# A change to a kernel

A Trainium2 kernel in raw Bass. Each change is traced through the code before it is run; then its result is given, and at the end why.

## The inputs

From the reference program:

~~~python
D_MODEL = 1024
BATCH = 1
SEQ = 512
DEPTH = 1
DEC_BATCH = 1
DEC_SEQ = 32
PAST_LEN = 128
CHUNK = 64
WINDOW = 128
WIN_CHUNKS = WINDOW // CHUNK
BAND = (WIN_CHUNKS + 1) * CHUNK
D_MIX = D_MODEL
HEAD_DIM = 64
N_HEADS = 8
N_KV_HEADS = 2
GQA_GROUP = N_HEADS // N_KV_HEADS
D_ATTN = N_HEADS * HEAD_DIM
D_KV = N_KV_HEADS * HEAD_DIM
D_CONV = D_MIX - D_ATTN
CONV_WIDTH = 3
D_FF = 2816
D_PLE = 256
RMS_EPS = 1e-6
ATTN_SCALE = HEAD_DIM ** -0.5
Q_END = D_ATTN
K_END = Q_END + D_KV
V_END = K_END + D_KV
B_END = V_END + D_CONV
C_END = B_END + D_CONV
D_IN = C_END + D_CONV
kernel_name = 'hymba_swa_sink_shortconv_macaron_ple_step'
_drawn_inputs = setup_inputs
def setup_inputs(seed: int = 0) -> dict:
    key = jax.random.key(seed)
    ks = iter(jax.random.split(key, 40))
    nrm = lambda shape, scale=1.0: jax.random.normal(next(ks), shape, jnp.float32) * scale
    gain = lambda dim: 1.0 + nrm((DEPTH, dim), 0.01)
    return {
        'x_prompt': nrm((BATCH, SEQ, D_MODEL)),
        'x_sample': nrm((DEC_BATCH, DEC_SEQ, D_MODEL)),
        'cache_attn_k': nrm((DEPTH, DEC_BATCH, WINDOW, N_KV_HEADS, HEAD_DIM)),
        'cache_attn_v': nrm((DEPTH, DEC_BATCH, WINDOW, N_KV_HEADS, HEAD_DIM)),
        'cache_conv': nrm((DEPTH, DEC_BATCH, CONV_WIDTH - 1, D_CONV)),
        'p_prompt': nrm((DEPTH, BATCH, SEQ, D_PLE)),
        'p_sample': nrm((DEPTH, DEC_BATCH, DEC_SEQ, D_PLE)),
        'norm_ffn1_pre': gain(D_MODEL),
        'w_ffn1_gate_up': nrm((DEPTH, D_MODEL, 2 * D_FF), D_MODEL ** -0.5),
        'w_ffn1_down': nrm((DEPTH, D_FF, D_MODEL), D_FF ** -0.5),
        'norm_ffn1_post': gain(D_MODEL),
        'norm_mix_pre': gain(D_MODEL),
        'w_in': nrm((DEPTH, D_MODEL, D_IN), D_MODEL ** -0.5),
        'conv_w': nrm((DEPTH, CONV_WIDTH, D_CONV), CONV_WIDTH ** -0.5),
        'attn_sinks': nrm((DEPTH, N_HEADS), 0.5),
        'norm_attn_out': gain(D_ATTN),
        'norm_conv_out': gain(D_CONV),
        'w_out': nrm((DEPTH, D_MIX, D_MODEL), D_MIX ** -0.5),
        'norm_mix_post': gain(D_MODEL),
        'norm_ffn2_pre': gain(D_MODEL),
        'w_ffn2_gate_up': nrm((DEPTH, D_MODEL, 2 * D_FF), D_MODEL ** -0.5),
        'w_ffn2_down': nrm((DEPTH, D_FF, D_MODEL), D_FF ** -0.5),
        'norm_ffn2_post': gain(D_MODEL),
        'norm_ple_pre': gain(D_MODEL),
        'w_ple_gate': nrm((DEPTH, D_MODEL, D_MODEL), D_MODEL ** -0.5),
        'w_ple_proj': nrm((DEPTH, D_PLE, D_MODEL), D_PLE ** -0.5),
        'norm_ple_post': gain(D_MODEL),
    }
def setup_inputs(seed=0):
    import zlib
    import numpy as np
    out = dict(_drawn_inputs(seed))
    spreads = {}
    factors = {'norm_ffn1_pre': 5.996,
     'norm_ffn1_post': 8.0,
     'norm_mix_pre': 3.765,
     'attn_sinks': 64.0,
     'norm_attn_out': 198.06,
     'norm_conv_out': 198.196,
     'norm_mix_post': 46.658,
     'norm_ffn2_pre': 197.291,
     'norm_ffn2_post': 200.0,
     'norm_ple_pre': 171.639,
     'norm_ple_post': 200.0,
     'cache_conv': 4.669}
    for name, (base, spread) in spreads.items():
        noise = np.random.default_rng([zlib.crc32(name.encode()), seed]).standard_normal(out[name].shape)
        drawn = base * np.exp(spread * noise) if base else spread * noise
        out[name] = __import__('jax').numpy.asarray(drawn.astype(out[name].dtype))
    for name, factor in factors.items():
        out[name] = (out[name] * factor).astype(out[name].dtype)
    return out
~~~

## The kernel

This version passes the check below. Parts that the changes do not touch are left out, as marked.

~~~python
from contextlib import ExitStack
import concourse.bass as bass
from concourse import mybir
F32 = mybir.dt.float32
F32R = mybir.dt.float32r
ALU = mybir.AluOpType
ACT = mybir.ActivationFunctionType
AX_X = mybir.AxisListType.X
P = 128
SLOTS = 4
MAXK = 11
A, B = 0, 1
def encoder_layer(nc, t):
    SEQ, D = t["x_prompt"].shape[1:]
    DEC = t["x_sample"].shape[1]
    T = SEQ + DEC
    HT = T // 2
    KD = D // P
    FF = t["w_ffn1_down"].shape[1]
    KF = FF // P
    WINDOW = t["cache_attn_k"].shape[2]
    KP = t["p_prompt"].shape[3] // P
    DA = t["norm_attn_out"].shape[1]
    KA = DA // P
    CHUNK, DH = 64, 64
    SCALE = DH ** -0.5
# ... lines 27 to 29 left out
    XT = SEQ // P + 1
# ... lines 31 to 47 left out
    UP_GROUPS, DOWN_GROUPS = KF // 2, KD // 2
# ... lines 49 to 59 left out
    SQ0 = {"start": 0, "down1": 16, "mix": 48, "out": 64, "down2": 96, "ple": 128}
    Y0 = {"down1": 0, "out": 2 * KD, "down2": 4 * KD}
    PAIR0 = {"up1": 0, "up2": 2 * KF, "ple": 4 * KF}
    HALF0 = {"down1": 0, "down2": KD}
    SUM0 = {"start": 0, "down1": 2, "mix": 6, "out": 10, "down2": 14, "ple": 18}
    SUMMED = [8, 16, 30, 38, 40, 48, 52, 56, 60, 64, 76, 84, 88, 96, 110, 118, 120, 128, 140, 144]
# ... lines 66 to 70 left out
    with ctx:
        def sb(name, shape, dt=F32):
            return ctx.enter_context(nc.sbuf_tensor(name, shape, dt))
        def sem(name):
            return ctx.enter_context(nc.semaphore(name))
        def overlay(shapes):
            with ExitStack() as o:
                return [o.enter_context(nc.sbuf_tensor(n, s, d)) for n, s, d in shapes]
        r = sb("r", [P, KD, T])
        x_hi = sb("x_hi", [P, KD, T], F32R)
        y_down, = overlay([("y_down", [P, KD, T], F32)])
        x_lo = sb("x_lo", [P, KD, T], F32R)
# ... lines 83 to 86 left out
        ssq = sb("ssq", [P, 2, HT])
# ... lines 88 to 91 left out
        ones = sb("ones", [P, P])
        gT = sb("gT", [P, nrows])
        eps = sb("eps", [P, 1])
        x_tok, g_rows = overlay([("x_tok", [P, XT, D], F32), ("g_rows", [nrows, P], F32)])
        (m_hi, ac, zq, cv, cinp, zk, zv, v_band, probs, probs_t, k_cache, v_cache, k_new, k_own, v_own,
         conv_rows, conv_new, rmix, ssm, sinks, sink, nsink, mx, nm, se, es, rs, den) = overlay([
             ("m_hi", [P, KD, T], F32R),
             ("ac", [P, KD, T], F32),
             ("zq", [P, KA * T], F32), ("cv", [P, KA, T + 2], F32),
             ("cinp", [P, KA, T + 4], F32),
             ("zk", [P, T + WINDOW], F32),
             ("zv", [P, T], F32), ("v_band", [P, NCH, P], F32),
             ("probs", [P, 2, 2, 3 * CHUNK], F32), ("probs_t", [P, 2, 4, P], F32),
             ("k_cache", [P, P], F32), ("v_cache", [P, P], F32), ("k_new", [P, P], F32),
             ("k_own", [DEC, P], F32), ("v_own", [DEC, P], F32),
             ("conv_rows", [P, 2, 2, KA], F32), ("conv_new", [4 * KA, P], F32),
             ("rmix", [P, 2, HT], F32), ("ssm", [P, 4, HT], F32),
             ("sinks", [P, 8], F32), ("sink", [P, 3, 2], F32), ("nsink", [P, 3, 2], F32),
             ("mx", [P, 2, 2], F32), ("nm", [P, 2, 2], F32), ("se", [P, 2, 2], F32),
# ... lines 111 to 119 stand in the diff
        misc = ctx.enter_context(nc.psum_tensor("misc", [P, 4, 512], F32))
        bO, bS, bT = misc[:, 1, :], misc[:, 2, :], misc[:, 3, :]
        w_loaded = [sem(f"w_loaded{s}") for s in range(SLOTS)]
        hi_made, lo_made, half_used = sem("hi_made"), sem("lo_made"), sem("half_used")
        unit_done = sem("unit_done")
        x_in = [sem(f"x_in{i}") for i in range(XT)]
        g_in, cache_in, sink_in, p_in = sem("g_in"), sem("cache_in"), sem("sink_in"), sem("p_in")
        consts, turned_g, g_made = sem("consts"), sem("turned_g"), sem("g_made")
        x_turned, r_loaded = sem("x_turned"), sem("r_loaded")
        y_scaled, r_ready, x_hi_made, x_ready = sem("y_scaled"), sem("r_ready"), sem("x_hi_made"), sem("x_ready")
        squared, summed, sum_done = sem("squared"), sem("summed"), sem("sum_done")
        rooted, inverted = sem("rooted"), sem("inverted")
        g_scaled, gate_act, u_scaled = sem("g_scaled"), sem("gate_act"), sem("u_scaled")
        h_made, h_hi_made = sem("h_made"), sem("h_hi_made")
        h_ready = [sem("h_readyA"), sem("h_readyB")]
        y_ready = sem("y_ready")
        z_ready, z_part, conv_step = sem("z_ready"), sem("z_part"), sem("conv_step")
        rows_made, padded, sinks_made = sem("rows_made"), sem("padded"), sem("sinks_made")
        turned_v, band_ready, conv_turned, conv_out = sem("turned_v"), sem("band_ready"), sem("conv_turned"), sem("conv_out")
        scored, max_made, neg_max, sink_arg = sem("scored"), sem("max_made"), sem("neg_max"), sem("sink_arg")
        exp_made, den_made, den_inv, probs_ready = sem("exp_made"), sem("den_made"), sem("den_inv"), sem("probs_ready")
# ... lines 141 to 147 stand in the diff
            c = TASKS[d][0]
            return WINDOW + DEC if c == "sample" else min(c + 1, 3) * CHUNK
        def segments(d):
            c = TASKS[d][0]
            if c == "sample":
                return [(0, WINDOW, 0, v_cache[:]), (WINDOW, DEC, 1, v_own[:])]
            if c == 0:
                return [(0, CHUNK, 1, v_band[0:CHUNK, 0])]
# ... lines 156 to 164 left out
        def chunk_loads(c):
            s, j, slot = stage_of[c], c - C0[stage_of[c]], raw[:, c % SLOTS]
            cols = slice(j * P, j * P + P)
# ... lines 168 to 177 left out
            if s == "out":
                return [(slot[e * DH:(e + 1) * DH, 0:KA, :],
                         w_out[e * DA // 2:(e + 1) * DA // 2, cols].rearrange("(k p) n -> p k n", p=DH))
                        for e in range(2)] + \
                       [(slot[:, KA:KD, :], w_out[DA:D, cols].rearrange("(k p) n -> p k n", p=P))]
            return [(slot[:, 0:KD, :], w_gate[:, cols].rearrange("(k p) n -> p k n", p=P)),
                    (slot[:, KD:KD + KP, :], w_proj[:, cols].rearrange("(k p) n -> p k n", p=P))]
        def used(c):
# ... lines 186 to 191 left out
            if s == "ple":
                return unit_done, U0[s] + 4 * PLE_UNITS.index((j // 2, B)) + 2 + j % 2 + 1, 8
# ... lines 194 to 196 left out
        def psum(n):
            return bank[:, n % 4, 0:HT]
        def half(tile, k, h):
            return tile[:, k, h * HT:(h + 1) * HT]
        def gain(name, k):
            return gT[:, COL[name] + k:COL[name] + k + 1]
        def p_parts(dst, n):
            if n == KP:
# ... lines 205 to 215 stand in the diff
            return 0 if SUM0["mix"] <= n < SUM0["out"] else sum_half(n)
        def sum_bank(n):
            return misc[:, sum_place(n), 0:HT]
        block = ctx.enter_context(nc.Block())
        @block.sync
        def _(sp):
            def load_up(s, i):
                for j in range(4):
                    c = C0[s] + j
                    if isinstance(i, int):
                        if c + 4 * i >= SLOTS:
                            sp.wait_ge(lo_made, c + 4 * i - SLOTS + 1)
                    else:
                        sp.wait_ge(lo_made, i * 4 + (c - SLOTS + 1))
                    sp.dma_start(raw[:, c % SLOTS, 0:KD, :], up[s][j % 2, i * 2 + j // 2])\
                        .then_inc(w_loaded[c % SLOTS], 16)
            def load_down(s, i):
                for j in range(4):
                    c = C0[s] + j
                    sp.wait_ge(lo_made, i * 4 + (c - SLOTS + 1))
                    sp.dma_start(raw[:, c % SLOTS], down[s][i * 2 + j // 2, j % 2])\
                        .then_inc(w_loaded[c % SLOTS], 16)
            def load_short(cs):
                for c in cs:
                    sp.wait_ge(lo_made, c - SLOTS + 1)
                    for dst, src in chunk_loads(c):
                        sp.dma_start(dst, src).then_inc(w_loaded[c % SLOTS], 16)
            for i in range(XT - 1):
                sp.dma_start(x_tok[:, i, :], t["x_prompt"][0, i * P:(i + 1) * P, :]).then_inc(x_in[i], 16)
            sp.dma_start(x_tok[0:DEC, XT - 1, :], t["x_sample"][0]).then_inc(x_in[XT - 1], 16)
            for s, d in (("up1", "down1"), ("up2", "down2")):
                load_up(s, 0)
                with sp.Fori(1, UP_GROUPS) as i:
                    load_up(s, i)
                with sp.Fori(0, DOWN_GROUPS) as i:
                    load_down(d, i)
                if s == "up1":
                    load_short(range(C0["mix"], C0["up2"]))
            load_short(range(C0["ple"], C0["ple"] + SLOTS))
            sp.wait_ge(unit_done, U0["ple"] - 2)
            sp.dma_start(p_tok[:, 0:XT - 1, 0:KP * P], t["p_prompt"][0, 0].rearrange("(i p) n -> p i n", p=P))\
# ... lines 257 to 270 stand in the diff
            nc.gpsimd.memset(eps[:], EPS).then_inc(consts, 1)
            nc.gpsimd.memset(ident[:], 0.0).then_inc(consts, 1)
            pool.wait_ge(consts, 3)
            nc.gpsimd.affine_select(out=ident[:], in_=ident[:], compare_op=ALU.not_equal, fill=1.0, base=0,
                                    pattern=[[-1, P]], channel_multiplier=1).then_inc(consts, 1)
            def add(s, dst, first, i=0, per=0):
                pool.wait_ge(squared, i * per + (s + 1))
                if first:
                    nc.gpsimd.tensor_copy(dst, sq[:, s % 2, :]).then_inc(summed, 1)
                else:
                    pool.wait_ge(summed, i * per + s)
                    nc.gpsimd.tensor_tensor(dst, dst, sq[:, s % 2, :], ALU.add).then_inc(summed, 1)
            def run(s, h, n, fresh):
                for k in range(n):
                    add(s + k, ssq[:, h, :], fresh and k == 0)
            def groups(s0, per_half, n_groups):
                run(s0, A, per_half, True)
                run(s0 + per_half, B, per_half, True)
                if n_groups > 3:
                    with pool.Fori(1, n_groups - 1) as i:
                        for j in range(2 * per_half):
                            add(s0 + j, ssq[:, j // per_half, :], False, i, 2 * per_half)
                last = s0 + 2 * per_half * (n_groups - 1)
                return last
            def last_group(s, per_half):
                for h in (A, B):
# ... lines 297 to 299 left out
            run(SQ0["start"], A, KD, True)
            run(SQ0["start"] + KD, B, KD, True)
# ... lines 302 to 316 left out
        def _(act):
            def split_hi(c, i=0):
# ... lines 319 to 323 left out
                nc.scalar.activation(w_hi[:, s, 0:n, :], raw[:, s, 0:n, :], ACT.Copy).then_inc(hi_made, 1)
            def square(src, s, i=0, per=0):
                if s >= 2:
                    act.wait_ge(summed, i * per + (s - 1))
                return nc.scalar.activation(sq[:, s % 2, :], src, ACT.Square)
            def root(n, size):
                act.wait_ge(sum_done, n + 1)
                nc.scalar.activation(sum_bank(n), sum_bank(n), ACT.Sqrt, bias=eps[:], scale=1.0 / size)\
                    .then_inc(rooted, 1)
            def chain(ci, h, s, after={}):
# ... lines 334 to 336 left out
                for k in range(KD):
                    if post is None:
                        act.wait_ge(r_loaded, k + 1 if h == A else KD + 1)
                    else:
                        act.wait_ge(r_ready, 16 * (ci - 1) + 8 * h + k + 1)
                    nc.scalar.activation(half(x_hi, k, h), half(r, k, h), ACT.Copy, scale=gain(pre, k))\
                        .then_inc(x_hi_made, 1)
                    square(half(r, k, h), s + k).then_inc(squared, 1)
                    if k in after:
                        after[k]()
            def up_gate(s, h, j, i):
                act.wait_ge(g_scaled, i * 4 + (PAIR0[s] + 2 * h + j + 1))
                nc.scalar.activation(tG[:, j, :], tG[:, j, :], ACT.Silu).then_inc(gate_act, 1)
            def up_hi(s, h, j, i):
                p0 = PAIR0[s] + 2 * h + j
                act.wait_ge(h_made, i * 4 + (p0 + 1))
                nc.scalar.activation(half(h_hi, i * 2 + j, h), tU[:, j, :], ACT.Copy).then_inc(h_hi_made, 1)
            def evacuate(u, y_tile, s, i=0):
                act.wait_ge(unit_done, i * 4 + (u + 1))
                square(psum(u), s, i, 4).then_inc(squared, 1)
                nc.scalar.activation(y_tile, psum(u), ACT.Copy).then_inc(y_ready, 1)
# ... lines 358 to 392 left out
            def up_stage(s, ci, s_b, n_pre):
# ... lines 394 to 404 left out
                last = UP_GROUPS - 1
                group(g0 + 4 * last, lambda h, j: up_pair(s, h, j, last))
            def down_stage(s, ci):
                g0, s0, n0, last = C0[s], SQ0[s], SUM0[s], DOWN_GROUPS - 1
# ... lines 409 to 423 left out
            for at, n, src in gain_rows:
                act.dma_start(g_rows[at:at + n, :], src).then_inc(g_in, 16)
# ... lines 426 to 448 left out
            def softmax_exp(d):
                b, n = d % 2, task_keys(d)
                act.wait_ge(neg_max, d + 1)
                for g in range(2):
                    nc.scalar.activation(probs[:, b, g, 0:n], bS[:, g * 192:g * 192 + n], ACT.Exp,
                                         bias=nm[:, b, g:g + 1], scale=SCALE, accum_out=rs[:, b, g:g + 1])
# ... lines 455 to 464 left out
            def mix_squares(n):
                kind, h = n % 2, n // 2
                for k in range(KA):
# ... lines 468 to 471 left out
                    square(half(ac, kind * KA + k, h), SQ0["mix"] + n * KA + k).then_inc(squared, 1)
            def mix_his(n):
                kind, h = n % 2, n // 2
                for k in range(KA):
                    act.wait_ge(m_scaled, n * KA + k + 1)
                    nc.scalar.activation(half(m_hi, kind * KA + k, h), half(ac, kind * KA + k, h), ACT.Copy,
                                         scale=gain("norm_conv_out" if kind else "norm_attn_out", k))\
# ... lines 479 to 486 left out
            nc.scalar.activation(v_band[:, 0:4, :], bS.rearrange("p (m c) -> p m c", m=4), ACT.Copy).then_inc(band_ready, 1)
            act.wait_ge(turned_v, 2)
            nc.scalar.activation(v_band[:, 4:7, :], bT[:, 0:3 * P].rearrange("p (m c) -> p m c", m=3), ACT.Copy)
            nc.scalar.activation(v_band[0:CHUNK, 7, :], bT[0:CHUNK, 3 * P:4 * P], ACT.Copy).then_inc(band_ready, 1)
# ... lines 491 to 494 left out
            nc.scalar.activation(k_own[:], bS[0:DEC, 3 * P:4 * P], ACT.Copy).then_inc(band_ready, 1)
# ... lines 496 to 499 left out
            act.dma_start(t["new_k_sample"].rearrange(flat)[WINDOW - DEC:WINDOW, :], k_own[:]).then_inc(state_stored, 16)
            act.dma_start(t["new_v_sample"].rearrange(flat)[WINDOW - DEC:WINDOW, :], v_own[:]).then_inc(state_stored, 16)
# ... lines 502 to 527 left out
            nc.scalar.activation(conv_new[:], bT[0:4 * KA, 0:P], ACT.Copy).then_inc(conv_out, 1)
# ... lines 529 to 535 left out
            def out_evacuate(i, h, j):
                for m in (2 * j, 2 * j + 1):
                    evacuate(U0["out"] + 8 * i + 4 * h + m, half(y_out, 4 * i + m, h),
                             SQ0["out"] + 8 * i + (4 + KD * i) * h + m)
            group(C0["out"], lambda h, j: out_evacuate(0, h, j))
            last_group(C0["out"] + 4, lambda h, j: out_evacuate(1, h, j), 2, SQ0["out"] + 12, SUM0["out"], False)
            act.wait_ge(state_stored, 16 * 8)
            up_stage("up2", 2, SQ0["down2"] - KD, SUM0["out"] + 3)
            down_stage("down2", 3)
            def ple_gate(g):
                for m in range(2):
                    act.wait_ge(g_scaled, 4 * KF + 2 * g + m + 1)
                    nc.scalar.activation(tG[:, m, :], tG[:, m, :], ACT.Sigmoid).then_inc(gate_act, 1)
            def ple_square(g):
# ... lines 550 to 579 stand in the diff
            def split_lo(c, i=0):
                n, s = width_of[c], c % SLOTS
                dve.wait_ge(hi_made, i * 4 + (c + 1))
                nc.vector.tensor_tensor(w_lo[:, s, 0:n, :], raw[:, s, 0:n, :], w_hi[:, s, 0:n, :].bitcast(F32),
                                        ALU.subtract).then_inc(lo_made, 1)
            def invert(n, dst):
                dve.wait_ge(rooted, n + 1)
                nc.vector.reciprocal(dst, sum_bank(n)).then_inc(inverted, 1)
                dve.wait_ge(inverted, n + 1)
            def chain_r(ci, h, y, n, after={}):
                post, e0 = CHAIN[ci][0], 16 * (ci - 1) + 8 * h
                def scale(k):
                    nc.vector.tensor_tensor(half(y, k, h), sum_bank(n), half(y, k, h), ALU.mult).then_inc(y_scaled, 1)
                invert(n, sum_bank(n))
                scale(0)
                for k in range(KD):
                    if k + 1 < KD:
                        scale(k + 1)
                    dve.wait_ge(y_scaled, e0 + k + 1)
                    nc.vector.scalar_tensor_tensor(half(r, k, h), half(y, k, h), gain(post, k), half(r, k, h),
                                                   ALU.mult, ALU.add).then_inc(r_ready, 1)
                    if k in after:
                        after[k]()
            def chain_lo(ci, h, ks=range(KD)):
                for k in ks:
                    dve.wait_ge(x_hi_made, 16 * ci + 8 * h + k + 1)
                    nc.vector.scalar_tensor_tensor(half(x_lo, k, h), half(r, k, h), gain(CHAIN[ci][1], k),
                                                   half(x_hi, k, h).bitcast(F32), ALU.mult, ALU.subtract)\
                        .then_inc(x_ready, 1)
            def up_scale(s, h, j, i):
                u = U0[s] + 4 * h + 2 * j
                dve.wait_ge(unit_done, i * 8 + (u + 1))
                nc.vector.tensor_tensor(tG[:, j, :], psum(u), rpre[:, h, :], ALU.mult).then_inc(g_scaled, 1)
                dve.wait_ge(unit_done, i * 8 + (u + 2))
                nc.vector.tensor_tensor(tU[:, j, :], psum(u + 1), rpre[:, h, :], ALU.mult).then_inc(u_scaled, 1)
            def up_hidden(s, h, j, i):
# ... lines 616 to 618 left out
                nc.vector.tensor_tensor(tU[:, j, :], tG[:, j, :], tU[:, j, :], ALU.mult).then_inc(h_made, 1)
# ... lines 620 to 635 left out
            def up_stage(s, ci, y, n_pre):
                g0, last = C0[s], UP_GROUPS - 1
# ... lines 638 to 651 left out
            def p_lo(n):
# ... lines 653 to 655 left out
                i.then_inc(p_ready, 1)
# ... lines 657 to 674 left out
            def down_stage(s, ci):
                g0, last = C0[s], DOWN_GROUPS - 1
# ... lines 677 to 681 left out
            nc.vector.tensor_copy(gT[:], bank[:, 0, 0:nrows]).then_inc(g_made, 1)
            dve.wait_ge(g_made, 1)
            for n in ("norm_ffn1_post", "norm_ffn2_post"):
                g = gT[:, COL[n]:COL[n] + KD]
                nc.vector.tensor_scalar(g, g, 0.5, None, ALU.mult).then_inc(g_made, 1)
            for k in range(KD):
                dve.wait_ge(x_turned, k + 1)
                nc.vector.tensor_copy(r[:, k, 0:SEQ], misc[:, k % 3, :]).then_inc(r_loaded, 1)
# ... lines 690 to 701 left out
            def evacuate(v):
# ... lines 703 to 705 left out
                ps, scale = psum(u), rpre[:, h, :]
                if kind == "v":
                    nc.vector.tensor_tensor(zv[:, h * HT:(h + 1) * HT], ps, scale, ALU.mult).then_inc(z_ready, 1)
                    return
                if kind == "q":
                    q_prompt = zq[:, 0:KA * SEQ].rearrange("p (c k n) -> p k c n", k=KA, n=CHUNK)[:, j]
                    q_sample = zq[:, KA * SEQ:KA * T].rearrange("p (k n) -> p k n", k=KA)[:, j]
                    whole, rest = divmod(HT, CHUNK)
# ... lines 714 to 719 left out
                    for a, b, dst in pieces:
                        src, by = ps[:, a:b], scale[:, a:b]
                        if len(dst.shape) == 3:
                            src, by = (z.rearrange("p (c n) -> p c n", n=CHUNK) for z in (src, by))
# ... lines 724 to 727 left out
                if kind in "xb":
                    tmp = (tG if kind == "x" else tU)[:, count["part"] % 2, :]
                    nc.vector.tensor_tensor(tmp, ps, scale, ALU.mult).then_inc(z_part, 1)
                    count["part"] += 1
                    dve.wait_ge(z_part, count["part"])
# ... lines 733 to 736 left out
                for n, (a, b) in enumerate(ranges):
# ... lines 738 to 745 left out
                    if kind == "x":
                        dst = cinp[:, j, token + pad:token + pad + b - a]
                        i = nc.vector.tensor_tensor(dst, dst, tmp[:, a:b], ALU.mult)
                    if kind == "b":
                        src = cv[:, j, token + pad - 2:token + pad - 2 + b - a]
                        i = nc.vector.tensor_tensor(ac[:, KA + j, token:token + b - a], src, tmp[:, a:b], ALU.mult)
                i.then_inc(z_ready, 1)
                if kind == "x":
# ... lines 754 to 757 left out
                    dst = cv[:, j, a:a + n]
                    for tap in range(3):
                        src, w = cinp[:, j, a + tap:a + tap + n], gain("conv_w", tap * KA + j)
# ... lines 761 to 768 left out
            def softmax_max(d):
# ... lines 770 to 777 left out
                nc.vector.tensor_tensor(se[:, b, :], sink[:, p, :], nm[:, b, :], ALU.add).then_inc(sink_arg, 1)
            def softmax_scale(d):
                b, n = d % 2, task_keys(d)
                dve.wait_ge(exp_made, d + 1)
                nc.vector.tensor_tensor(den[:, b, :], rs[:, b, :], es[:, b, :], ALU.add).then_inc(den_made, 1)
                dve.wait_ge(den_made, d + 1)
                nc.vector.reciprocal(den[:, b, :], den[:, b, :]).then_inc(den_inv, 1)
# ... lines 785 to 789 left out
            def attention_out(d):
                c, p = TASKS[d]
                dve.wait_ge(pv_done, d + 1)
                if c == "sample":
                    dst = ac[:, 0:KA, SEQ:T]
                else:
                    dst = ac[:, 2 * p:2 * p + 2, c * CHUNK:(c + 1) * CHUNK]
                nc.vector.tensor_copy(dst, bO[:, 0:P].rearrange("p (t n) -> p t n", n=dst.shape[2]))\
                    .then_inc(attn_ready, 1)
            def mix_norm(n):
# ... lines 800 to 802 left out
                def scale(k):
                    src = half(ac, kind * KA + k, h)
                    nc.vector.tensor_tensor(src, src, rmix[:, kind, :], ALU.mult).then_inc(m_scaled, 1)
# ... lines 806 to 832 left out
            nc.vector.tensor_scalar(nsink[:], sink[:], -1.0, None, ALU.mult).then_inc(sinks_made, 1)
            dve.wait_ge(sinks_made, 7)
            for v in range(20):
# ... lines 836 to 842 left out
                if v == 15:
                    for s, at in enumerate((SEQ, T + 2)):
# ... lines 845 to 857 left out
            last_group(C0["out"] + 4, 2, y_out, SUM0["out"], False)
            up_stage("up2", 2, y_out, SUM0["out"] + 3)
            down_stage("down2", 3)
            def ple_gate(g):
                dve.wait_ge(h_made, PAIR0["ple"] + 2 * g)
                for m in range(2):
                    u = U0["ple"] + 4 * g + m
                    dve.wait_ge(unit_done, u + 1)
                    nc.vector.tensor_tensor(tG[:, m, :], psum(u), rpre[:, PLE_UNITS[g][1], :], ALU.mult)\
                        .then_inc(g_scaled, 1)
            def ple_mul(g):
                i, h = PLE_UNITS[g]
                for m in range(2):
                    u = U0["ple"] + 4 * g + 2 + m
# ... lines 872 to 877 stand in the diff
            chain_lo(3, B)
            ple_mul(1)
            invert(SUM0["down2"] + 3, rpre[:, B, :])
            for g in range(2, 2 * DOWN_GROUPS):
                ple_gate(g)
                ple_mul(g)
# ... lines 884 to 896 stand in the diff
                n = len(tiles)
                for k, (slot, kk, hi, lo) in enumerate(tiles):
                    if hooks and k in hooks:
                        hooks[k]()
                    wh, wl = w_hi[:, slot, kk, :], w_lo[:, slot, kk, :]
                    nc.tensor.matmul(psum(u), wh, hi, start=(k == 0), stop=False)
                    nc.tensor.matmul(psum(u), wh, lo, start=False, stop=False)
                    mm = nc.tensor.matmul(psum(u), wl, hi, start=False, stop=(k == n - 1))
                    if marks and k in marks:
                        mm.then_inc(marks[k], 1)
                mm.then_inc(unit_done, 1)
            def all_sums(n, size=None):
                pe.wait_ge(summed, SUMMED[n])
                last = [m for m in range(n) if sum_place(m) == sum_place(n)]
                if last:
                    pe.wait_ge(inverted, last[-1] + 1)
                k = n - SUM0["mix"]
                src = ssm[:, k, :] if 0 <= k < 4 else ssq[:, sum_half(n), :]
                nc.tensor.matmul(sum_bank(n), ones[:], src, start=True, stop=True).then_inc(sum_done, 1)
            def hi_pass(pair, x_hi, h, wait, hooks={}):
                for k in range(KD):
# ... lines 918 to 920 left out
                    for u, c, ready in pair:
                        if k == 0:
                            ready()
                        for w in (w_hi, w_lo):
                            nc.tensor.matmul(psum(u), w[:, c % SLOTS, k, :], half(x_hi, k, h),
                                             start=(k == 0 and w is w_hi), stop=False)
            def lo_pass(u, c, x_lo, h, wait=None):
                for k in range(KD):
                    if wait:
                        wait(k)
                    mm = nc.tensor.matmul(psum(u), w_hi[:, c % SLOTS, k, :], half(x_lo, k, h),
                                          start=False, stop=(k == KD - 1))
                mm.then_inc(unit_done, 1)
# ... lines 934 to 943 left out
            def up_ready(s, i, h, pos):
                if h == A:
                    pe.wait_ge(lo_made, i * 4 + (C0[s] + pos + 1))
                if not (isinstance(i, int) and i == 0 and h == A):
                    pe.wait_ge(g_scaled if pos % 2 == 0 else u_scaled, i * 4 + (PAIR0[s] + 2 * h + pos // 2 - 2 + 1))
# ... lines 949 to 963 left out
            def down_group(s, i, up_s, hooks_b={}):
                for h in (A, B):
                    if isinstance(i, int) and i == 0:
                        pe.wait_ge(h_ready[h], KF * (1 if s == "down1" else 2))
                    for m in range(2):
# ... lines 969 to 977 left out
                        tiles = [((c + k // MAXK) % SLOTS, k % MAXK, half(h_hi, k, h), half(h_lo, k, h))
# ... lines 979 to 981 left out
            def down_stage(s, up_s, hooks_b):
                last = DOWN_GROUPS - 1
# ... lines 984 to 987 left out
            def turn(dst, src, n=P):
                return nc.tensor.transpose(dst, src, ident[0:n, 0:n])
            pe.wait_ge(consts, 4)
            pe.wait_ge(g_in, 16 * 13)
            turn(bank[:, 0, 0:nrows], g_rows[:], nrows).then_inc(turned_g, 1)
            for k in range(KD):
                if k >= 3:
                    pe.wait_ge(r_loaded, k - 2)
                for i in range(XT - 1):
                    if k == 0:
                        pe.wait_ge(x_in[i], 16)
                    tr = turn(misc[:, k % 3, i * P:(i + 1) * P], x_tok[:, i, k * P:(k + 1) * P])
                tr.then_inc(x_turned, 1)
            pe.wait_ge(x_in[XT - 1], 16)
            for k in range(KD):
                tr = turn(bT[:, k * DEC:(k + 1) * DEC], x_tok[0:DEC, XT - 1, k * P:(k + 1) * P], DEC)
            tr.then_inc(x_turned, 1)
# ... lines 1005 to 1007 left out
            def scores(d, g):
# ... lines 1009 to 1019 left out
                mm = nc.tensor.matmul(bS[:, g * 192:g * 192 + task_keys(d)], q, keys, start=True, stop=True)
                mm.then_inc(scored, 1)
            def turn_probs(d):
# ... lines 1023 to 1025 left out
                for first, rows, place, _ in segments(d):
                    for g in range(2):
                        at = (2 * place + g) * P
                        tr = turn(bT[0:rows, at:at + P], probs[:, d % 2, g, first:first + rows])
                tr.then_inc(turned_p, 1)
            def weigh(d):
# ... lines 1032 to 1035 left out
                for g in range(2):
                    for n, (_, rows, place, values) in enumerate(segs):
                        mm = nc.tensor.matmul(bO[g * DH:(g + 1) * DH, 0:P], values[:, g * DH:(g + 1) * DH],
                                              probs_t[0:rows, d % 2, 2 * place + g, :],
                                              start=(n == 0), stop=(n == len(segs) - 1))
                mm.then_inc(pv_done, 1)
            def turn_kv(part):
                if part == 0:
                    pe.wait_ge(z_ready, 8)
                    for m in range(4):
                        tr = turn(bS[:, m * P:(m + 1) * P], zv[:, m * CHUNK:m * CHUNK + P])
                    tr.then_inc(turned_v, 1)
                    for m in range(4, 7):
                        tr = turn(bT[:, (m - 4) * P:(m - 3) * P], zv[:, m * CHUNK:m * CHUNK + P])
                    turn(bT[0:CHUNK, 3 * P:4 * P], zv[:, 7 * CHUNK:SEQ]).then_inc(turned_v, 1)
                else:
# ... lines 1052 to 1056 left out
                    turn(bS[0:DEC, 3 * P:4 * P], zk[:, SEQ + WINDOW:SEQ + WINDOW + DEC]).then_inc(turned_v, 1)
# ... lines 1058 to 1071 left out
            for v, (tile, h) in list(enumerate(MIX_UNITS))[8:]:
# ... lines 1073 to 1089 left out
                if d == 18:
# ... lines 1091 to 1093 left out
                    turn(bT[0:4 * KA, 0:P], conv_rows[:].rearrange("p s r k -> p (s r k)")).then_inc(conv_turned, 1)
# ... lines 1095 to 1102 left out
            for v in range(2 * KD):
                i, h, pos = v // 8, v % 8 // 4, v % 4
                if i == 0 and pos == 0:
                    units = [(U0["out"] + w, C0["out"] + w % 4, lambda w=w: out_ready(w)) for w in range(v, v + 4)]
                    hooks = {2: lambda: all_sums(SUM0["mix"] + 2), 5: lambda: all_sums(SUM0["mix"] + 3)} if h == A else {}
                    hi_pass(units[0:2], m_hi, h, lambda k: pe.wait_ge(m_hi_made, 8 * h + k + 1), hooks)
                    hi_pass(units[2:4], m_hi, h, lambda k: None)
                    for n, (u, c, _) in enumerate(units):
                        lo_pass(u, c, m_lo, h, None if n else lambda k: pe.wait_ge(m_ready, 8 * h + k + 1))
                if i:
                    out_ready(v)
                    slot = (C0["out"] + 4 + pos) % SLOTS
                    product(U0["out"] + v, [(slot, k, half(m_hi, k, h), half(m_lo, k, h)) for k in range(KD)],
                            {6: lambda: all_sums(n1)} if v == 12 else None)
            up_stage("up2", 2, {2: lambda: all_sums(n1 + 1), 5: lambda: all_sums(n1 + 2)}, {}, n1 + 3)
            def turn_p(part):
                pe.wait_ge(p_in, 32)
                if part < KP:
                    for i in range(XT - 1):
                        tr = turn(misc[:, 2 + part, i * P:(i + 1) * P], p_tok[:, i, part * P:(part + 1) * P])
                    tr.then_inc(p_turned, 1)
                    return
                pe.wait_ge(p_ready, 1)
                for k in range(KP):
                    tr = turn(misc[:, 2, k * DEC:(k + 1) * DEC], p_tok[0:DEC, XT - 1, k * P:(k + 1) * P], DEC)
                tr.then_inc(p_turned, 1)
            n2 = SUM0["down2"]
            down_stage("down2", "up2", {0: {5: lambda: all_sums(n2), 20: lambda: (turn_p(0), turn_p(1))},
                                        1: {13: lambda: turn_p(2), 17: lambda: all_sums(n2 + 1)}})
            def ple_ready(v):
                g, pos = divmod(v, 4)
                i, h = PLE_UNITS[g]
                if h == A and pos < 2:
                    pe.wait_ge(lo_made, C0["ple"] + 2 * i + pos + 1)
                if v < 4:
# ... lines 1138 to 1143 stand in the diff
                    hi_pass(gates, x_hi, h, lambda k: pe.wait_ge(x_hi_made, 48 + 8 * h + k + 1),
                            {4: lambda: all_sums(n2 + 2)} if h == A else {2: lambda: all_sums(n2 + 3)})
                    for n, (u, c, _) in enumerate(gates):
                        lo_pass(u, c, x_lo, h, None if n else lambda k: pe.wait_ge(x_ready, 48 + 8 * h + k + 1))
                else:
# ... lines 1149 to 1177 stand in the diff
        "norm_mix_post", "norm_ffn2_pre", "w_ffn2_gate_up", "w_ffn2_down", "norm_ffn2_post",
        "norm_ple_pre", "w_ple_gate", "w_ple_proj", "norm_ple_post"]
def kernel(**inputs):
    import numpy as np
    import concourse.bacc as bacc
    from concourse.bass_utils import run_bass_kernel_spmd
    nc = bacc.Bacc("TRN2", target_bir_lowering=False, num_devices=1, dynamic_dma_scratch_size=1024)
    arrays, tensors = {}, {}
# ... lines 1186 to 1190 left out
    outs = [("y_prompt", inputs["x_prompt"].shape), ("y_sample", inputs["x_sample"].shape),
# ... lines 1192 to 1198 left out
~~~

## The check

Each version is built for the chip and then run in the instruction-level simulator with its race detector on. The run must end, and the outputs must be finite and agree with the reference within bounds. A version can fail by a data race, a semaphore race, a deadlock, NaN or inf, wrong values, a read of memory that it has not written, or a refusal by the build. The simulator fills memory that was never written with NaN and refuses most reads of bytes that still belong to an earlier tile.

## Change 1, to the kernel above

~~~diff
--- before.py
+++ after.py
@@ -111,9 +111,10 @@
              ("es", [P, 2, 2], F32), ("rs", [P, 2, 2], F32), ("den", [P, 2, 2], F32)])
         _, m_lo, y_out = overlay([("pad_m_hi", [P, KD, T], F32), ("m_lo", [P, KD, T], F32R),
                                   ("y_out", [P, KD, T], F32)])
-        pT_hi, pT_lo, y_ple, p_tok, out_tok = overlay([
+        pT_hi, pT_lo, y_ple, p_tok, out_tok, y_gain, rms_tok, rstd_tok = overlay([
             ("pT_hi", [P, 2 * KP, T], F32R), ("pT_lo", [P, 2 * KP, T], F32R), ("y_ple", [P, KD, T], F32),
-            ("p_tok", [P, XT, T], F32), ("out_tok", [P, XT, D], F32)])
+            ("p_tok", [P, XT, T], F32), ("out_tok", [P, XT, D], F32), ("y_gain", [P, KD, T], F32),
+            ("rms_tok", [P, XT + 1], F32), ("rstd_tok", [P, XT], F32)])
         h_hi = sb("h_hi", [P, KF, T], F32R)
         h_lo = sb("h_lo", [P, KF, T], F32R)
         bank = ctx.enter_context(nc.psum_tensor("bank", [P, 4, 512], F32))
@@ -141,7 +142,8 @@
         turned_p, probs_turned, pv_done, attn_ready = sem("turned_p"), sem("probs_turned"), sem("pv_done"), sem("attn_ready")
         m_scaled, m_hi_made, m_ready = sem("m_scaled"), sem("m_hi_made"), sem("m_ready")
         p_turned, p_hi_made, p_ready = sem("p_turned"), sem("p_hi_made"), sem("p_ready")
-        o_turned, o_by_act, o_by_dve = sem("o_turned"), sem("o_by_act"), sem("o_by_dve")
+        y_gained, r_turned, r_tok_made = sem("y_gained"), sem("r_turned"), sem("r_tok_made")
+        y_turned, tok_rooted, tok_inverted, out_made = sem("y_turned"), sem("tok_rooted"), sem("tok_inverted"), sem("out_made")
         stored, state_stored = sem("stored"), sem("state_stored")
         MIX_UNITS = [(m, h) for g in range(0, len(MIX), 4) for h in (A, B) for m in MIX[g:g + 4]]
         def task_keys(d):
@@ -205,11 +207,11 @@
                 src = misc[:, 2, 0:KP * DEC].rearrange("p (k n) -> p k n", k=KP)
                 return [(dst[:].rearrange("p (k h) t -> p h k t", h=2)[:, B, :, TB:HT], src)]
             return [(dst[:, 2 * n, 0:HT], misc[:, 2 + n, 0:HT]), (dst[:, 2 * n + 1, 0:TB], misc[:, 2 + n, HT:SEQ])]
+        def token_tile(tt):
+            return P if tt < XT - 1 else DEC
         def out_banks(tt):
-            return (misc[:, 2:4], bank[:, 0:2], bank[:, 2:4], misc[:, 2:4], bank[:, 0:2])[tt]
-        def out_part(tt, part):
-            n = P if tt < XT - 1 else DEC
-            return out_tok[0:n, tt, part * D // 2:(part + 1) * D // 2], out_banks(tt)[0:n, part, :]
+            return (misc[:, 0:2], misc[:, 2:4], misc[:, 0:2], misc[:, 2:4], bank[:, 0:2])[tt]
+        TOKEN_SUMS = [((0, 1), misc[:, 3]), ((2, 3, 4), bank[:, 3])]
         def sum_half(n):
             return n if n < 2 else n % 2 if n >= SUM0["ple"] else (n - 2) // 2 % 2
         def sum_place(n):
@@ -257,14 +259,13 @@
                 .then_inc(p_in, 16)
             sp.dma_start(p_tok[0:DEC, XT - 1, 0:KP * P], t["p_sample"][0, 0]).then_inc(p_in, 16)
             load_short(range(C0["ple"] + SLOTS, NCHUNK))
-            for i in range(XT):
-                n = P if i < XT - 1 else DEC
-                sp.wait_ge(o_by_act, 2 * i + 2 if i < 2 else i + 3)
-                if i >= 2:
-                    sp.wait_ge(o_by_dve, i - 1)
-                dst = t["y_prompt"][0, i * P:(i + 1) * P, :] if i < XT - 1 else t["y_sample"][0]
-                sp.dma_start(dst, out_tok[0:n, i, :]).then_inc(stored, 16)
-            sp.wait_ge(stored, 16 * XT)
+            for tt in range(XT):
+                dst = t["y_prompt"][0, tt * P:(tt + 1) * P, :] if tt < XT - 1 else t["y_sample"][0]
+                for part in range(2):
+                    cols = slice(part * D // 2, (part + 1) * D // 2)
+                    sp.wait_ge(out_made, 2 * tt + part + 1)
+                    sp.dma_start(dst[:, cols], out_tok[0:token_tile(tt), tt, cols]).then_inc(stored, 16)
+            sp.wait_ge(stored, 16 * 2 * XT)
         @block.gpsimd
         def _(pool):
             nc.gpsimd.memset(ones[:], 1.0).then_inc(consts, 1)
@@ -550,30 +551,44 @@
                 i, h = PLE_UNITS[g]
                 for m in range(2):
                     act.wait_ge(h_made, 4 * KF + 2 * g + m + 1)
-                    square(half(y_ple, 2 * i + m, h), SQ0["ple"] + 2 * g + m).then_inc(squared, 1)
+                    y = half(y_ple, 2 * i + m, h)
+                    square(y, SQ0["ple"] + 2 * g + m).then_inc(squared, 1)
+                    nc.scalar.activation(half(y_gain, 2 * i + m, h), y, ACT.Copy, scale=gain("norm_ple_post", 2 * i + m))\
+                        .then_inc(y_gained, 1)
+            def copy_r(tt):
+                n = token_tile(tt)
+                act.wait_ge(r_turned, tt + 1)
+                nc.scalar.activation(out_tok[0:n, tt, :].rearrange("p (b c) -> p b c", b=2), misc[0:n, 2:4, :], ACT.Copy)\
+                    .then_inc(r_tok_made, 1)
+            def token_roots(k):
+                act.wait_ge(sum_done, SUM0["ple"] + k + 1)
+                tiles, columns = TOKEN_SUMS[k]
+                whole = [tt for tt in tiles if tt < XT - 1]
+                i = nc.scalar.activation(rms_tok[:, whole[0]:whole[-1] + 1], columns[:, 0:len(whole)], ACT.Sqrt,
+                                         bias=eps[:], scale=1.0 / D)
+                if XT - 1 in tiles:
+                    i = nc.scalar.activation(rms_tok[0:DEC, XT - 1:XT], columns[0:DEC, len(whole):len(whole) + 1],
+                                             ACT.Sqrt, bias=eps[0:DEC], scale=1.0 / D)
+                i.then_inc(tok_rooted, 1)
             chain(3, B, SQ0["ple"] - KD, {3: lambda: ple_gate(0)})
             ple_square(0)
             ple_gate(1)
             ple_square(1)
+            copy_r(0)
             root(SUM0["down2"] + 3, D)
             for g in range(2, 2 * DOWN_GROUPS):
                 ple_gate(g)
+                if g == 6:
+                    token_roots(0)
+                if g == 2 * DOWN_GROUPS - 1:
+                    nc.scalar.activation(rms_tok[:, XT:XT + 1], eps[:], ACT.Sqrt)
                 ple_square(g)
                 if g < 4:
                     for m in range(2):
                         split_hi(C0["ple"] + 2 * g + m)
-                if g == 5:
-                    root(SUM0["ple"], D)
-            def copy_out(tt, parts):
-                for part in parts:
-                    act.wait_ge(o_turned, tt + 1)
-                    dst, src = out_part(tt, part)
-                    nc.scalar.activation(dst, src, ACT.Copy).then_inc(o_by_act, 1)
-            copy_out(0, (0, 1))
-            root(SUM0["ple"] + 1, D)
-            copy_out(1, (0, 1))
-            for tt in range(2, XT):
-                copy_out(tt, (0,))
+                if g <= XT:
+                    copy_r(g - 1)
+            token_roots(1)
             act.wait_ge(state_stored, 16 * 8)
         @block.vector
         def _(dve):
@@ -872,6 +887,24 @@
                     dve.wait_ge(gate_act, PAIR0["ple"] + 2 * g + m + 1)
                     dve.wait_ge(unit_done, u + 1)
                     nc.vector.tensor_tensor(half(y_ple, 2 * i + m, h), psum(u), tG[:, m, :], ALU.mult).then_inc(h_made, 1)
+            def token_inverse(k):
+                dve.wait_ge(tok_rooted, k + 1)
+                tiles = TOKEN_SUMS[k][0]
+                whole = [tt for tt in tiles if tt < XT - 1]
+                cols = slice(whole[0], whole[-1] + 1)
+                i = nc.vector.reciprocal(rstd_tok[:, cols], rms_tok[:, cols])
+                if XT - 1 in tiles:
+                    i = nc.vector.reciprocal(rstd_tok[0:DEC, XT - 1:XT], rms_tok[0:DEC, XT - 1:XT])
+                i.then_inc(tok_inverted, 1)
+                dve.wait_ge(tok_inverted, k + 1)
+            def finish(tt):
+                n = token_tile(tt)
+                dve.wait_ge(y_turned, tt + 1)
+                dve.wait_ge(r_tok_made, tt + 1)
+                for part in range(2):
+                    out = out_tok[0:n, tt, part * D // 2:(part + 1) * D // 2]
+                    nc.vector.scalar_tensor_tensor(out, out_banks(tt)[0:n, part, :], rstd_tok[0:n, tt:tt + 1], out,
+                                                   ALU.mult, ALU.add).then_inc(out_made, 1)
             chain_r(3, B, y_down, SUM0["down2"] + 2, {3: lambda: ple_gate(0)})
             ple_mul(0)
             ple_gate(1)
@@ -884,13 +917,12 @@
                 if g < 4:
                     for m in range(2):
                         split_lo(C0["ple"] + 2 * g + m)
-                if g == 5:
-                    chain_r(4, A, y_ple, SUM0["ple"])
-            chain_r(4, B, y_ple, SUM0["ple"] + 1)
+                if g == 6:
+                    token_inverse(0)
+                    finish(0), finish(1)
+            token_inverse(1)
             for tt in range(2, XT):
-                dve.wait_ge(o_turned, tt + 1)
-                dst, src = out_part(tt, 1)
-                nc.vector.tensor_copy(dst, src).then_inc(o_by_dve, 1)
+                finish(tt)
         @block.tensor
         def _(pe):
             def product(u, tiles, hooks=None, marks=None):
@@ -1138,6 +1170,43 @@
                     pe.wait_ge(y_ready, Y0["down2"] + 2 * KD - 3 + v)
                 else:
                     pe.wait_ge(g_scaled if pos < 2 else h_made, PAIR0["ple"] + 2 * (g - 1) + pos % 2 + 1)
+            def turn_r(tt):
+                n = token_tile(tt)
+                if tt == 0:
+                    pe.wait_ge(p_ready, KP + 1)
+                else:
+                    pe.wait_ge(r_tok_made, tt)
+                pe.wait_ge(r_ready, 16 * 3)
+                for k in range(KD):
+                    tr = turn(misc[0:n, 2 + k // 4, k % 4 * P:(k % 4 + 1) * P], r[:, k, tt * P:tt * P + n])
+                tr.then_inc(r_turned, 1)
+            def turn_y(tt, ks):
+                n, last = token_tile(tt), ks[-1] == KD - 1
+                if ks[0] == 0:
+                    if tt == 1:
+                        pe.wait_ge(r_tok_made, XT)
+                        pe.wait_ge(tok_rooted, 1)
+                    if tt in (2, 3):
+                        pe.wait_ge(out_made, 2 * (tt - 1))
+                    if tt == 4:
+                        pe.wait_ge(g_scaled, PAIR0["ple"] + 2 * 2 * DOWN_GROUPS)
+                pe.wait_ge(y_gained, 12 if tt < 2 else 16 if last else 14)
+                for k in ks:
+                    tr = turn(out_banks(tt)[0:n, k // 4, k % 4 * P:(k % 4 + 1) * P], y_gain[:, k, tt * P:tt * P + n])
+                if last:
+                    tr.then_inc(y_turned, 1)
+            def token_sums(k):
+                pe.wait_ge(summed, SUMMED[SUM0["ple"] + k])
+                if k == 0:
+                    pe.wait_ge(r_tok_made, XT)
+                else:
+                    pe.wait_ge(h_made, PAIR0["ple"] + 2 * 2 * DOWN_GROUPS)
+                tiles, columns = TOKEN_SUMS[k]
+                for c, tt in enumerate(tiles):
+                    n = token_tile(tt)
+                    mm = nc.tensor.matmul(columns[0:n, c:c + 1], ssq[:].rearrange("p h t -> p (h t)")[:, tt * P:tt * P + n],
+                                          ones[:, 0:1], start=True, stop=True)
+                mm.then_inc(sum_done, 1)
             for g, (i, h) in enumerate(PLE_UNITS):
                 gates = [(U0["ple"] + 4 * g + m, C0["ple"] + 2 * i + m, lambda v=4 * g + m: ple_ready(v)) for m in range(2)]
                 if i == 0:
@@ -1149,29 +1218,24 @@
                     for m, (u, c, ready) in enumerate(gates):
                         ready()
                         product(u, x_tiles(c % SLOTS, h),
-                                {3: lambda: all_sums(SUM0["ple"])} if g == 6 and m else None)
+                                {6: lambda: token_sums(0)} if g == 6 and m else None)
                 if g == 0:
                     pe.wait_ge(p_ready, KP + 1)
+                if 1 <= g <= XT:
+                    turn_r(g - 1)
+                if g == 6:
+                    turn_y(0, range(KD)), turn_y(1, range(KD))
+                if g == 7:
+                    turn_y(2, range(KD - 2)), turn_y(3, range(KD - 2))
                 for m in range(2):
                     v, c = 4 * g + 2 + m, C0["ple"] + 2 * i + m
                     ple_ready(v)
                     product(U0["ple"] + v, [(c % SLOTS, KD + k, pT_hi[:, 2 * k + h, 0:HT], pT_lo[:, 2 * k + h, 0:HT])
                                             for k in range(KP)])
-            def turn_out(tt):
-                n = P if tt < XT - 1 else DEC
-                pe.wait_ge(r_ready, 56 if tt < 2 else 64)
-                if tt == 3:
-                    pe.wait_ge(o_by_act, 2)
-                if tt == 4:
-                    pe.wait_ge(o_by_act, 4)
-                for k in range(KD):
-                    tr = turn(out_banks(tt)[0:n, k // 4, k % 4 * P:(k % 4 + 1) * P], r[:, k, tt * P:tt * P + n])
-                tr.then_inc(o_turned, 1)
-            pe.wait_ge(h_made, PAIR0["ple"] + 2 * KD)
-            turn_out(0)
-            all_sums(SUM0["ple"] + 1)
-            for tt in range(1, XT):
-                turn_out(tt)
+            turn_y(4, range(KD - 2))
+            for tt in range(2, XT):
+                turn_y(tt, range(KD - 2, KD))
+            token_sums(1)
 _INS = ["x_prompt", "x_sample", "cache_attn_k", "cache_attn_v", "cache_conv", "p_prompt", "p_sample",
         "norm_ffn1_pre", "w_ffn1_gate_up", "w_ffn1_down", "norm_ffn1_post",
         "norm_mix_pre", "w_in", "conv_w", "attn_sinks", "norm_attn_out", "norm_conv_out", "w_out",
~~~

### Trace

1. The hunks, in order.
 - Overlay: gains `y_gain`, `rms_tok` and `rstd_tok` after `out_tok`.
 - Semaphores: `o_turned`, `o_by_act`, `o_by_dve` go. `y_gained`, `r_turned`, `r_tok_made`, `y_turned`, `tok_rooted`, `tok_inverted`, `out_made` come.
 - `out_banks`: tiles 0 to 4 on misc 0:2, misc 2:4, misc 0:2, misc 2:4, bank 0:2. `TOKEN_SUMS` uses misc 3 and bank 3.
 - SP: ten half-row stores, each after an `out_made` value.
 - ACT: `y_gain` writes, `copy_r`, `token_roots`, a dummy Sqrt. The ple roots and `copy_out` go.
 - DVE: `token_inverse` and `finish` replace both `chain_r(4, ...)` calls and the copies.
 - PE: `turn_r`, `turn_y` and `token_sums` replace `turn_out` and the ple `all_sums`.

2. Space. The overlay holds pT_hi 8704, pT_lo 8704, y_ple 17408, p_tok 10880, out_tok 20480 and y_gain 17408 bytes: 83584, plus 24 and 20. `overlay` frees its tensors, so `h_hi` and `h_lo` lie over them, 2 x 47872 = 95744 bytes. The new buffers fit inside that span. `p_tok` and `out_tok` keep their places.

3. Is `h_lo` still read when `y_gain` (66176 to 83584) or `out_tok` is written? The first `y_gain` write follows `h_made` 89, and DVE made that after `unit_done` U0["ple"]+3. The Trainium skill's TensorE page says matmuls start and complete in program order, so every down2 read of `h_hi` and `h_lo` is over. `copy_r(0)` waits for `r_turned` 1, later still on PE. `y_out` also overlaps `out_tok`; its DVE reads precede `r_ready` 48, which `turn_r` awaits. The ACT wait `state_stored, 16 * 8` before up2 covers the old stores. Ordered.

4. Order of PLE_UNITS. It is not printed. DVE does `ple_gate(1)` before `invert(SUM0["down2"] + 3, rpre[:, B, :])`, so entry 1 is an A unit. SUMMED[18] = 140 = 128 + 12 puts all four A units in g 0 to 5, with two B units. Old `turn_out` agrees. The printed facts fit (0,A),(1,A),(0,B),(1,B),(2,A),(3,A),(2,B),(3,B). The slot reuse of four chunks and splits at g = 2, 3 fit it as well.

5. Final `r`. `chain_r(3, B)` has e0 = 40 and ends at 48, matching `r_ready, 16 * 3`. `chain_r(4)` is gone, so nothing rewrites `r` or `y_ple` later. No printed wait asks for more than 48. The other waits on `inverted` 19 or 20 were in removed code; pool lines 302 to 316 are left out.

6. `turn_r` and `copy_r`, first trips. PE g=1: `turn_r(0)` waits `p_ready` 3, so the p tiles in misc 2 and 3 have been consumed, then `r_ready` 48. ACT `copy_r(0)` comes after `ple_square(1)`, whose input needs the g=1 products, which follow `turn_r(0)` on PE without needing the copy. Could `root(SUM0["down2"] + 3)` behind `copy_r(0)` block? Its sum is in the B `hi_pass` at g=2, ahead of `turn_r(1)`, and needs `chain(3, B)` on ACT and `chain_r(3, B)` and `ple_gate(1)` on DVE, all earlier. No cycle.

7. Middle and last trip. PE g=3: `turn_r(2)` waits `r_tok_made` 2, from `copy_r(1)` at the end of ACT g=2. Before it stand `ple_square(2)` and the splits of chunks 4 and 5, which need unit g=2 at the latest. At g=5 `turn_r(4)` waits 4, from ACT g=4. `copy_r(4)` at ACT g=5 brings 5. Each turn waits for the previous copy, so misc 2:4 never has PE and ACT together.

8. `token_sums(0)` is hook 6 of an eight-tile product (g=6, m=1), so it does run. It needs `summed` 140 (squares through g=5) and `r_tok_made` 5, both available without g=6. Tokens 0 to 255 lie inside ssq half A (272 wide). The output is [128,1], columns 0 and 1 of misc 3, each with its own start. Open accumulation is in bank 1 of `bank`, another bank, so its bits survive.

9. `turn_y(0)` writes misc 0:2 with no explicit wait for the old sums there. Who read those last? `invert(SUM0["down2"] + 3, ...)` on DVE, which itself waits on `inverted`. PE at g=6 has waited in `ple_ready` for g=5 `g_scaled`, later on DVE. That line closes it, ACT's root included through `rooted`.

10. `turn_y(1)` on misc 2:4 waits `r_tok_made` 5 and `tok_rooted` 1. ACT runs `token_roots(0)` right after `ple_gate(6)`, which needs just the g=6 gates, done before on PE. It does not stand behind `ple_square(6)`, which would have made a cycle. DVE does `ple_mul(6)` before `finish(0)`; its products follow `turn_y(1)`, which needs no `finish`. Progress holds.

11. g=7: `turn_y(2)` waits `out_made` 2 and `turn_y(3)` waits 4, from finishes 0 and 1, placed before `ple_gate(7)` on DVE. `y_gained` 14 means g=6, (2,B), so k = 0 to 5 are whole in both halves. Value 12 covers all of A for tokens below 256; 16 covers k = 6, 7. After the loop `turn_y(4)` waits `g_scaled` 88 + 16 = 104, so gate banks 0:2 are read. The split transposes never accumulate and touch distinct columns. `y_turned` rises in tile order 0, 1, 2, 3, 4.

12. `token_sums(1)` on bank 3 waits `h_made` 104, the last `ple_mul`, and `summed` 144. Columns 0, 1, 2 match tiles 2, 3, 4; ACT reads [:, 0:2] and [0:32, 2:3]. Tile 2 crosses the halves, and the flattened `ssq` is contiguous over 544. One increment follows two ACT instructions; the PSUM page calls the ScalarE and VectorE queues strict FIFO, and both writes are small and of one kind. The dummy Sqrt writes column 5, which none reads, from initialised `eps`.

13. Does same-queue order suffice on DVE for `rstd_tok`? `dve.wait_ge(tok_inverted, k + 1)` stands before `finish`; the pair of reciprocals at k=1 increments on the second, with the first ahead in FIFO.

14. Values and operands. The result is r + (y·gain)·rstd, with mean over D and eps inside the root, as before. `finish` has one PSUM tensor, one SBUF tensor, and an SBUF [n,1] scalar, all from partition 0: legal. `copy_r` reads two PSUM banks in 1024 elements, within ACT's PSUM limit. The fp32 transposes write fp32. `gain("norm_ple_post", ...)` was already a gT column.

15. Stores. SP waits 2·tt+part+1, the exact order of `out_made`; the final count is 160 = 16·10. Tile 4 uses 32 rows. The semaphore count grows by four.

16. Weighing. No fault was found. The riskiest new access is `turn_y(1)` into misc 2:4, shared by `r` copies and token sums; `pe.wait_ge(tok_rooted, 1)` with `r_tok_made` 5 closes it. Remaining doubt lies in the left-out pool lines. The forecast is a pass.

Verdict before the run: it passes the check (chance of passing: 88 in 100).

### Result

The version passed the check.

## Why change 1 passed

A near version deadlocked:

~~~text
DeadlockException: Deadlock detected!
simulate(): machine quiescent with 6 timeline(s) still parked — deadlock:
  Core 0: DVE waits for PE, PE waits for ACT, ACT waits for DVE.
  The program has branches, so an instruction said to be still to come may never run.
  Core 0: DVE is stuck at I-3743 (TensorTensor, kernel.py:889): unit_done (Sem107) is 286 and must be >= 287. PE I-8707 (Matmult, kernel.py:936) would add 1, but comes 14 instructions after I-8692, where PE is stuck; 5 more instructions would add to it.
[cut]
~~~

From that version to this one:

~~~diff
--- before.py
+++ after.py
@@ -579,4 +579,6 @@
             for g in range(2, 2 * DOWN_GROUPS):
                 ple_gate(g)
+                if g == 6:
+                    token_roots(0)
                 if g == 2 * DOWN_GROUPS - 1:
                     nc.scalar.activation(rms_tok[:, XT:XT + 1], eps[:], ACT.Sqrt)
@@ -587,6 +589,4 @@
                 if g <= XT:
                     copy_r(g - 1)
-                if g == 6:
-                    token_roots(0)
             token_roots(1)
             act.wait_ge(state_stored, 16 * 8)
~~~

The easiest place to break was the three-engine loop around `turn_y(1, range(KD))` at g = 6. On PE it waits `pe.wait_ge(tok_rooted, 1)` and stands before the two g = 6 projection products. DVE's `ple_mul(6)` needs those products, and ACT's `ple_square(6)` needs `h_made` 101 and 102 from `ple_mul(6)`. So `token_roots(0)` must come before `ple_square(6)` on ACT. The passing version has `if g == 6: token_roots(0)` directly after `ple_gate(6)`, whose inputs are the g = 6 gate units. Those units, and the `token_sums(0)` hook inside the second one, precede the turns on PE.

The near version put `token_roots(0)` after `ple_square(g)`. Its message shows the loop: "DVE waits for PE, PE waits for ACT, ACT waits for DVE". With 88 + 16 + 36 + 16 + 88 + 16 = 260 units before ple, `unit_done` 286 means both g = 6 gates are done, and 287 is the first g = 6 projection product. DVE I-3743 is therefore `ple_mul(6)`, m = 0. PE is parked at I-8692, ahead of that product's last matmul I-8707; likely this is the `tok_rooted` wait in `turn_y(1)`, as the shown text does not name the PE semaphore. The deciding rule, that each engine takes its own stream in order, comes from the code and the message.

The trace in hindsight. The forecast was right. Step 10 decided it: it placed `token_roots(0)` ahead of `ple_square(6)` and said that standing behind it "would have made a cycle", which is the near version's failure. Step 4 inferred the order of `PLE_UNITS`, whose definition is left out; the inference agrees with `SUMMED[18]` = 140 and with 12 squares through g = 5. Step 5 rested partly on left-out pool lines, and step 8 on the left-out `x_tiles`. The pass settles those doubts for the simulator only; a run on a chip is not run.

To carry over. When a PE transpose that reuses a PSUM bank is given a wait on an ACT result and placed before products, check that ACT issues that result before any instruction that waits, through DVE, for those same products.
